# A change to a kernel

A Trainium2 kernel in Tile. Each change is traced through the code before it is run; then its result is given, and at the end why.

## The inputs

From the reference program:

~~~python
D_MODEL = 1024
BATCH = 1
SEQ = 512
DEPTH = 1
D_CONV = D_MODEL // 2
CONV_WIDTH = 31
GROUP_DIM = 64
N_HEADS = 8
N_KV_HEADS = 2
HEAD_DIM = 64
D_ATTN = N_HEADS * HEAD_DIM
D_KV = N_KV_HEADS * HEAD_DIM
WINDOW = 128
BLOCK = 128
D_IN = 2 * D_CONV + D_ATTN + 2 * D_KV
N_GROUPS = 4
EXPERTS_PER_GROUP = 8
N_EXPERTS = N_GROUPS * EXPERTS_PER_GROUP
TOP_K = 2
D_EXPERT = D_MODEL // 4
ALPHA = (2.0 * DEPTH) ** 0.25
BETA = (8.0 * DEPTH) ** -0.25
EPS = 1e-5
NEG_INF = -1e30
kernel_name = "hymba_conformer_swa_sink_hmoe_deepnorm_adaln"
_drawn_inputs = setup_inputs
def setup_inputs(seed: int = 0) -> dict:
    key = jax.random.key(seed)
    ks = jax.random.split(key, 32)
    L, D = DEPTH, D_MODEL
    nrm = lambda k, shp, s: jax.random.normal(k, shp, jnp.float32) * s
    col_scale = jnp.concatenate([
        jnp.full((2 * D_CONV,), BETA), jnp.ones((D_ATTN + D_KV,)), jnp.full((D_KV,), BETA)])
    return {
        "x": nrm(ks[0], (BATCH, SEQ, D), 1.0),
        "c": nrm(ks[1], (BATCH, D), 1.0),
        "w_ada": nrm(ks[2], (L, D, 6 * D), 0.5 * D ** -0.5),
        "b_ada": nrm(ks[3], (L, 6 * D), 0.02),
        "w_in": nrm(ks[4], (L, D, D_IN), D ** -0.5) * col_scale,
        "b_in": nrm(ks[5], (L, D_IN), 0.02),
        "conv_w": nrm(ks[6], (L, CONV_WIDTH, D_CONV), CONV_WIDTH ** -0.5),
        "conv_b": nrm(ks[7], (L, D_CONV), 0.02),
        "conv_ln_g": 1.0 + nrm(ks[8], (L, D_CONV), 0.02),
        "conv_ln_b": nrm(ks[9], (L, D_CONV), 0.02),
        "conv_out_g": 1.0 + nrm(ks[10], (L, D_CONV), 0.02),
        "sinks": nrm(ks[11], (L, N_HEADS), 0.5),
        "attn_out_g": 1.0 + nrm(ks[12], (L, D_ATTN), 0.02),
        "w_out": nrm(ks[13], (L, D_CONV + D_ATTN, D), (D_CONV + D_ATTN) ** -0.5 * BETA),
        "b_out": nrm(ks[14], (L, D), 0.02),
        "ln1_g": 1.0 + nrm(ks[15], (L, D), 0.02),
        "ln1_b": nrm(ks[16], (L, D), 0.02),
        "w_router_group": nrm(ks[17], (L, D, N_GROUPS), D ** -0.5),
        "b_router_group": nrm(ks[18], (L, N_GROUPS), 0.01),
        "w_router_expert": nrm(ks[19], (L, D, N_EXPERTS), D ** -0.5),
        "b_router_expert": nrm(ks[20], (L, N_EXPERTS), 0.01),
        "w_gate": nrm(ks[21], (L, N_EXPERTS, D, D_EXPERT), D ** -0.5 * BETA),
        "w_up": nrm(ks[22], (L, N_EXPERTS, D, D_EXPERT), D ** -0.5 * BETA),
        "w_down": nrm(ks[23], (L, N_EXPERTS, D_EXPERT, D), D_EXPERT ** -0.5 * BETA),
        "ln2_g": 1.0 + nrm(ks[24], (L, D), 0.02),
        "ln2_b": nrm(ks[25], (L, D), 0.02),
    }
def setup_inputs(seed=0):
    import zlib
    import numpy as np
    out = dict(_drawn_inputs(seed))
    spreads = {}
    factors = {'b_ada': 4.806,
     'b_in': 5.545,
     'conv_b': 7.882,
     'conv_ln_g': 8.0,
     'conv_ln_b': 8.0,
     'conv_out_g': 8.0,
     'sinks': 8.0,
     'attn_out_g': 8.0,
     'b_out': 8.0,
     'ln1_g': 2.848,
     'ln1_b': 2.85,
     'w_router_group': 4.556,
     'b_router_group': 8.0,
     'w_router_expert': 4.519,
     'b_router_expert': 8.0,
     'w_gate': 4.15,
     'w_up': 3.991,
     'w_down': 4.012,
     'ln2_g': 2.859,
     'ln2_b': 2.806}
    for name, (base, spread) in spreads.items():
        noise = np.random.default_rng([zlib.crc32(name.encode()), seed]).standard_normal(out[name].shape)
        drawn = base * np.exp(spread * noise) if base else spread * noise
        out[name] = __import__('jax').numpy.asarray(drawn.astype(out[name].dtype))
    for name, factor in factors.items():
        out[name] = (out[name] * factor).astype(out[name].dtype)
    return out
~~~

## The kernel

This version passes the check below. Parts that the changes do not touch are left out, as marked.

~~~python
from contextlib import ExitStack
import concourse.bass as bass
import concourse.tile as tile
from concourse import mybir
from concourse.masks import make_identity
from concourse._compat import with_exitstack
F32 = mybir.dt.float32
F32R = mybir.dt.float32r
BF = mybir.dt.bfloat16
F16 = mybir.dt.float16
I32 = mybir.dt.int32
U32 = mybir.dt.uint32
AF = mybir.ActivationFunctionType
ALU = mybir.AluOpType
ET = mybir.EngineType
AX = mybir.AxisListType
P = 128
SEQ = 512
D = 1024
NB = 4
KD = 8
NE = 32
FE = 256
DC = 512
TAPS = 31
ALPHA = 2.0 ** 0.25
EPS = 1e-5
BIGN = -1e30
NOSLOT = 4096.0
@with_exitstack
def hymba_block(ctx, tc, x, c, w_ada, b_ada, w_in, b_in, conv_w, conv_b, conv_ln_g, conv_ln_b,
                conv_out_g, sinks, attn_out_g, w_out, b_out, ln1_g, ln1_b, w_rg, b_rg, w_re, b_re,
                w_gate, w_up, w_down, ln2_g, ln2_b, out, dbg=None):
# ... lines 34 to 38 left out
    def pool(name, bufs=1, **kw):
        return ctx.enter_context(tc.tile_pool(name=name, bufs=bufs, **kw))
    cst = pool("cst")
# ... lines 42 to 44 left out
    ps1 = ExitStack()
# ... lines 46 to 50 left out
    pc1 = p1.enter_context(tc.tile_pool(name="cst1", bufs=1, side="right"))
    inp = ExitStack()
    pi = inp.enter_context(tc.tile_pool(name="inp", bufs=1, side="right"))
    def psA(name):
        return ps.tile([P, 512], F32, tag="A", name=name, bufs=4)
    def psB(name):
        return ps.tile([P, 512], F32, tag="B", name=name, bufs=2)
    def pstp(name):
        return ps.tile([P, 512], F32, tag="tp", name=name, bufs=2)
    def w4(name, dt=F32):
        return pr.tile([P, D], dt, tag="w4", name=name, bufs=4)
    def k2(name, dt=F32):
        return ph.tile([P, 512], dt, tag="k2", name=name, bufs=3)
    def bcast(ap, n):
        return bass.AP(tensor=ap.tensor, offset=ap.offset, ap=[[0, n]] + [list(a) for a in ap.ap])
    V, S, G = nc.vector, nc.scalar, nc.gpsimd
    class InOrder:
        def matmul(self, *a, **kw):
            return tc.keep_in_program_order(nc.tensor.matmul(*a, **kw))
        def transpose(self, *a, **kw):
            return tc.keep_in_program_order(nc.tensor.transpose(*a, **kw))
    T = InOrder()
# ... lines 73 to 93 left out
    xacc = cst.tile([P, NB, D], F32, name="xacc")
# ... lines 95 to 115 left out
    for key, src in (("bq", b_in[0, 1024:1536]), ("ag", attn_out_g[0])):
# ... lines 117 to 140 left out
    def load_ada0(i, h):
        def go(t):
            src = w_ada[4 * h * P:4 * (h + 1) * P, 0:2048].rearrange("(kk p) (v q n) -> p kk v q n", kk=4, v=2, q=4)
# ... lines 144 to 149 left out
    def load_in(c0, c1=None):
# ... lines 151 to 160 left out
    def load_quarter(i):
        cs = slice(i * 256, (i + 1) * 256)
# ... lines 163 to 177 left out
    ident = cst.tile([P, P], F32, name="ident")
# ... lines 179 to 192 left out
    onesb = pc1.tile([P, P], BF, name="onesb")
    V.memset(onesb, 1.0)
    triu = pc1.tile([P, P], BF, name="triu")
    G.affine_select(out=triu, in_=onesb, pattern=[[1, P]], compare_op=ALU.is_gt, fill=0.0,
                    base=0, channel_multiplier=-1)
    maskf = k2("maskf")[:, 0:256]
    V.memset(maskf, 0.0)
    G.affine_select(out=maskf[:, 0:128], in_=maskf[:, 0:128], pattern=[[1, P]],
                    compare_op=ALU.is_gt, fill=BIGN, base=0, channel_multiplier=-1)
    G.affine_select(out=maskf[:, 128:256], in_=maskf[:, 128:256], pattern=[[-1, P]],
                    compare_op=ALU.is_ge, fill=BIGN, base=0, channel_multiplier=1)
    maskb = pc1.tile([P, 256], BF, name="maskb")
    G.tensor_copy(maskb, maskf)
    iota1 = cst.tile([P, 800], F16, name="iota1")
    G.iota(iota1, pattern=[[1, 800]], base=0, channel_multiplier=0, allow_small_or_imprecise_dtypes=True)
    iota0 = pc1.tile([P, 32], F32, name="iota0")
    G.iota(iota0, pattern=[[1, 32]], base=0, channel_multiplier=0, allow_small_or_imprecise_dtypes=True)
# ... lines 210 to 216 left out
    tp = pstp("tp_stc")
# ... lines 218 to 227 left out
    col = pc1.tile([P, 64], F32, name="col")
# ... lines 229 to 232 left out
    def columns():
        tp = pstp("tp_stg")
        T.transpose(tp[:, 0:64], stg, ident[0:64, 0:64])
        V.tensor_copy(col, tp[:, 0:64])
        tp = pstp("tp_cw")
# ... lines 238 to 241 left out
    def x_t(k):
        tp = pstp("tp_x")
# ... lines 244 to 246 left out
    def ada0(acc, i, h):
        t = ck["a0", i, h].rearrange("p (kk n) -> p kk n", kk=4)
        for j in range(4):
            T.matmul(acc[j * 32:(j + 1) * 32, :], crep[:, 4 * h + j, :], t[:, j, :], start=h == 0, stop=h == 1,
                     tile_position=(0, j * 32))
# ... lines 252 to 254 left out
    def finish0(acc, i):
# ... lines 256 to 260 left out
        ks = slice(2 * i, 2 * i + 2)
# ... lines 262 to 277 left out
    units = []
# ... lines 279 to 286 left out
    def split(u, a):
# ... lines 288 to 291 left out
        for i, src in enumerate(srcs):
            cs = slice(i * w, (i + 1) * w)
# ... lines 294 to 299 left out
    def split4(u, i):
        src = units[u][1]()[0][:, 2 * i:2 * i + 2, :]
# ... lines 302 to 342 left out
    held = {}
    def post_ua(g, acc):
        held[g] = acc
    def post_ub(g, acc):
        sg = pm_.tile([P, 512], F32, tag="sg", name="sg", bufs=2)
        S.activation(sg, acc, AF.Sigmoid, bias=C("bu", 4 + g))
# ... lines 349 to 358 left out
        S.activation(kT, acc, AF.Identity, bias=C("bkv", 0))
    def post_v(acc):
        vT = pm_.tile([P, 512], F32, tag="sg", name="vT", bufs=2)
        S.activation(vT, acc, AF.Identity, bias=C("bkv", 1))
        held["v"] = vT
        RW.done()
    def v_t():
        tp = pstp("tp_v")
# ... lines 367 to 464 left out
    T = nc.tensor
# ... lines 466 to 481 left out
    pr0 = rws.enter_context(tc.tile_pool(name="rows0", bufs=1, side="right", reuse_waits="tile"))
    row = {}
    att = ExitStack()
    pa_ = att.enter_context(tc.tile_pool(name="att", bufs=1, reuse_waits="tile"))
# ... lines 486 to 500 left out
    def rstd(pm, nm, rt=None, bias=epst):
# ... lines 502 to 504 left out
        S.activation(rt, rt, AF.Exp, scale=-0.5)
# ... lines 506 to 512 left out
    def scores(b, h):
        k0, ks = keys(b)
# ... lines 515 to 524 left out
    def maxima(b, h):
# ... lines 526 to 529 left out
        nm, es, rs = st_[b, "s"]
        hs = slice(4 * h, 4 * h + 4)
# ... lines 532 to 536 left out
    def exponentials(b, h):
        k0 = keys(b)[0]
        nm, es, rs = st_[b, "s"]
# ... lines 540 to 545 left out
    def denominators(b):
        nm, es, rs = st_[b, "s"]
        V.tensor_add(rs, rs, es)
        V.scalar_tensor_tensor(rs, rs, EPS, rs, op0=ALU.mult, op1=ALU.mult)
    def weights_t(b):
        k0 = keys(b)[0]
        ex = st_[b, "ex"]
        for kt in range(k0, 2):
            for s in range(2):
                tp = pstp("tp_p")
# ... lines 556 to 627 left out
    Yd = dram.tile([2 * SEQ, D], F32, name="Yd")
# ... lines 629 to 656 left out
    for i, src in enumerate((flat[1, 1024:2048], ln1_b[0])):
# ... lines 658 to 665 left out
    V.tensor_scalar(sc2, sc2, 1.0, None, op0=ALU.add)
# ... lines 667 to 701 left out
    row["lg"] = pr0.tile([P, D], F32, tag="rw", name="rlg")
    nc.sync.dma_start(row["lg"], bcast(ln1_g[0], P))
    S.activation(row["lg"], row["lg"], AF.Copy, scale=ALPHA)
    wo = [ck["wo", i // 2][:, (i % 2) * D:(i % 2 + 1) * D].rearrange("p (c k) -> p c k", k=KD) for i in range(KD)]
    pr = rws.enter_context(tc.tile_pool(name="rows", bufs=1, side="right", reuse_waits="tile"))
    slots = [grp[0], grp[1]]
    W = {}
    loads = [(q, i) for q in range(8) for i in range(6)]
    nld = [0]
    def load_group(t, q, i, eng=None):
        eng = eng or nc.sync
        if i < 4:
            t = t.rearrange("p (j m k f) -> p j m (k f)", j=4, m=2, k=2)
            for m, w in enumerate((w_gate, w_up)):
# ... lines 716 to 723 left out
    def emit_loads(upto):
        while nld[0] < min(upto, len(loads)):
            q, i = loads[nld[0]]
            W[q, i] = load_group(slots[nld[0] % NG], q, i)
            nld[0] += 1
    emit_loads(2)
    xhd = dram.tile([SEQ, D], F32, name="xhd")
    Aall = pc1.tile([P, NB, 32], BF, name="Aall")
    def small(nm, n, dt=F32):
        return pr.tile([P, n], dt, tag=f"s_{nm}{n}", name=nm, bufs=2 if nm in ("mv", "ve", "nmr", "st", "dd") else 1)
    sx = {}
    def oproj(b, hf, mids={}):
        if hf == 0:
            sx[b, "st"] = small("st", 12)
            sx[b, "xh"] = pr.tile([P, D], F32, name=f"xh{b}")
        po = psA("po")
        for i, k in enumerate([4, 5, 6, 7, 0, 1, 2, 3]):
# ... lines 741 to 744 left out
        xv = sx[b, "xh"].rearrange("t (k p) -> t p k", p=P)[:, :, 4 * hf:4 * hf + 4]
        tv = xacc[:, b, :].rearrange("t (p k) -> t p k", k=KD)[:, :, 4 * hf:4 * hf + 4]
        V.tensor_tensor(xv, po.rearrange("t (c k) -> t c k", k=4), tv, op=ALU.add)
        V.bn_stats(sx[b, "st"][:, hf * 6:(hf + 1) * 6], sx[b, "xh"][:, hf * 512:(hf + 1) * 512])
    def moments(b):
# ... lines 750 to 752 left out
        V.tensor_scalar(ve, mv[:, 1:2], EPS / ALPHA ** 2, None, op0=ALU.add)
        rst = small(f"rst{b}", 1)
        G.tensor_tensor(rst, ve, mhalf, op=ALU.pow)
        nmr = small("nmr", 1)
        V.scalar_tensor_tensor(nmr, mv[:, 0:1], -1.0, rst, op0=ALU.mult, op1=ALU.mult)
        lgb = small(f"lgb{b}", 40)
        V.scalar_tensor_tensor(lgb, csb, nmr, brb, op0=ALU.mult, op1=ALU.add)
        sx[b, "n"] = rst, nmr, lgb
    def normal(b):
        xh = sx[b, "xh"]
        S.activation(xh, xh, AF.Identity, bias=sx[b, "n"][1], scale=sx[b, "n"][0])
        nc.sync.dma_start(xhd[b * P:(b + 1) * P, :], xh)
    def residual1(b):
        tv = xacc[:, b, :].rearrange("t (p k) -> t p k", k=KD)
        G.tensor_tensor(tv, sx[b, "xh"].rearrange("t (k p) -> t p k", p=P),
                        row["lg"].rearrange("t (p k) -> t p k", k=KD), op=ALU.mult)
    def transposed(b, hf):
        xh = sx[b, "xh"]
        if hf == 0:
            sx[b, "xhT"] = pr.tile([P, KD, P], F32, tag="xhT", name="xhT")
        tp = pstp("tp_h")
        for q in range(4):
            T.transpose(tp[:, q * P:(q + 1) * P], xh[:, (4 * hf + q) * P:(4 * hf + q + 1) * P], ident)
        S.copy(sx[b, "xhT"][:, 4 * hf:4 * hf + 4, :].rearrange("p k t -> p (k t)"), tp)
    def logits(b, ks=range(KD)):
        for k in ks:
            T.matmul(pls[:, b, :], sx[b, "xhT"][:, k, :], wr[:, k, :], start=k == 0, stop=k == KD - 1)
    rt_ = {}
    def choose(bs):
# ... lines 782 to 784 left out
        for i, b in enumerate(bs):
            V.scalar_tensor_tensor(lg[:, i, :], pls[:, b, :], sx[b, "n"][0], sx[b, "n"][2], op0=ALU.mult, op1=ALU.add)
# ... lines 787 to 795 left out
        V.tensor_tensor(om, iota0[:, None, 0:4].to_broadcast([P, n, 4]), gf[:, :, None].to_broadcast([P, n, 4]),
                        op=ALU.not_equal)
        em = small("em", 32 * n).rearrange("p (b c) -> p b c", b=n)
        for i in range(n):
            V.scalar_tensor_tensor(em[:, i, :].rearrange("p (g e) -> p g e", g=4),
                                   om[:, i, :, None].to_broadcast([P, 4, 8]), BIGN,
                                   lg[:, i, 8:40].rearrange("p (g e) -> p g e", g=4), op0=ALU.mult, op1=ALU.add)
# ... lines 803 to 811 left out
        V.tensor_tensor(E, iota0[:, None, :].to_broadcast([P, 2 * n, 32]), ef[:, :, None].to_broadcast([P, 2 * n, 32]),
                        op=ALU.is_equal)
        Ev = E.rearrange("p (b k) e -> p b k e", k=2)
        V.tensor_add(Aall[:, b0:b0 + n, :], Ev[:, :, 0, :], Ev[:, :, 1, :])
        dd = small("dd", 6 * n).rearrange("p (b c) -> p b c", b=n)
        V.tensor_sub(dd[:, :, 0:4], lg[:, :, 0:4], g8[:, :, 0:1].to_broadcast([P, n, 4]))
        V.tensor_sub(dd[:, :, 4:6], e8[:, :, 0:2], e8[:, :, 0:1].to_broadcast([P, n, 2]))
        rt_[b0] = dd
    def exps(b):
        S.activation(rt_[b], rt_[b], AF.Exp)
    def rank(bs):
        for b in bs:
            T.matmul(prk[:, b, :], triu, Aall[:, b, :], start=True, stop=b == 0, skip_group_check=True)
            for bb in range(b):
                T.matmul(prk[:, b, :], onesb, Aall[:, bb, :], start=False, stop=bb == b - 1, skip_group_check=True)
    def first_slots(bs):
# ... lines 828 to 832 left out
        rt = k2("rt")[:, 0:64 * n].rearrange("p (b k e) -> p b k e", b=n, k=2)
        V.tensor_mul(rt, Ev, prk[:, b0:b0 + n, None, :].to_broadcast([P, n, 2, 32]))
        V.tensor_reduce(rk, rt.rearrange("p b k e -> p (b k) e"), axis=AX.X, op=ALU.add)
        R = R32[:, 2 * b0:2 * (b0 + n), :]
        V.tensor_tensor(R, iota0[:, None, :].to_broadcast([P, 2 * n, 32]), rk[:, :, None].to_broadcast([P, 2 * n, 32]),
                        op=ALU.is_equal)
        Lt = Ltok[:, 2 * b0:2 * (b0 + n), :]
        V.tensor_tensor(Lt, E, s4[:, b0:b0 + n, :, 0].rearrange("p b k -> p (b k)")[:, :, None]
                        .to_broadcast([P, 2 * n, 32]), op=ALU.mult)
    def slots0(bs):
        for b in bs:
            for k in range(2):
                c = 2 * b + k
                for j in range(4):
                    T.matmul(psl[j * 32:(j + 1) * 32, 0:8], R32[:, c, :], Ltok[:, c, 8 * j:8 * j + 8],
                             start=c == 0, stop=c == 7, tile_position=(0, j * 32), skip_group_check=True)
    def gates(bs):
# ... lines 850 to 853 left out
        V.tensor_reduce(gs, dd[:, :, 0:4], axis=AX.X, op=ALU.add)
        es = small("es", n)
        V.tensor_reduce(es, dd[:, :, 4:6], axis=AX.X, op=ALU.add)
# ... lines 857 to 859 left out
        V.tensor_mul(w2, dd[:, :, 4:6], es[:, :, None].to_broadcast([P, n, 2]))
        V.tensor_copy(s4[:, b0:b0 + n, :, 1].bitcast(F32R), w2)
        V.tensor_sub(s4[:, b0:b0 + n, :, 2], w2, s4[:, b0:b0 + n, :, 1])
    def tables(b):
        L = pr.tile([P, 2, 32], F32, tag="L", name="L", bufs=2)
        V.tensor_tensor(L, Eall[:, 2 * b:2 * b + 2, :], s4[:, b, :, 3:4].to_broadcast([P, 2, 32]), op=ALU.mult)
        def products():
            for k in range(2):
                c = 2 * b + k
                for j in range(4):
                    T.matmul(psl[j * 32:(j + 1) * 32, 8:16], R32[:, c, :], L[:, k, 8 * j:8 * j + 8],
                             start=False, stop=c == 7, tile_position=(0, j * 32), skip_group_check=True)
        return products
    def first_rows(bs):
        n = len(bs)
        cs = slice(2 * bs[0], 2 * (bs[0] + n))
# ... lines 876 to 878 left out
        o2 = k2("o2")[:, 0:256 * n].rearrange("p (c j r) -> p c j r", j=4, r=32)
        V.tensor_tensor(o2, Eall[:, cs, :].rearrange("p c (j q) -> p c j q", q=8)[:, :, :, 0:1].to_broadcast([P, 2 * n, 4, 32]),
                        R32[:, cs, None, :].to_broadcast([P, 2 * n, 4, 32]), op=ALU.mult)
        ov = o2.rearrange("p (b k) j r -> p b k (j r)", k=2)
        V.tensor_add(OH[:, bs[0]:bs[0] + n, :], ov[:, :, 0, :], ov[:, :, 1, :])
    def gather0(b, ks=range(KD)):
        for k in ks:
            T.matmul(xg0[k // 4][:, (k % 4) * P:(k % 4 + 1) * P], sx[b, "xh"][:, k * P:(k + 1) * P], OH[:, b, :],
                     start=b == 0 and k % 4 == 0, stop=b == NB - 1, skip_group_check=True)
    rtt = pc1.tile([P, D], F32, tag="bm", name="rtt")
    OH = rtt[:, 0:512].rearrange("p (b s) -> p b s", b=NB)
# ... lines 890 to 892 left out
    rkall = pr.tile([P, 2 * NB], F32, name="rkall")
    oproj(0, 0)
    att_out(2)
    psm = psB("psm")
    prk = psm[:, 0:128].rearrange("p (b e) -> p b e", b=NB)
    pcn = psm[:, 128:160]
    pls = psm[:, 192:352].rearrange("p (b c) -> p b c", b=NB)
# ... lines 900 to 907 left out
    def tabs(b):
        if b >= 0:
            slots0([b])
            done[b]()
    for b in range(1, NB):
        if b > 1:
            gates([b - 2])
            done[b - 2] = tables(b - 2)
        oproj(b, 0, {3: lambda: (transposed(b - 1, 1), weights_t(3) if b == 1 else None),
                     6: lambda: (logits(b - 1), normal(b - 1), residual1(b - 1))})
        if b == 1:
            values(3)
        choose([b - 1])
        exps(b - 1)
        oproj(b, 1, {1: lambda: tabs(b - 2), 4: lambda: transposed(b, 0), 6: lambda: (
            rank([b - 1]), first_slots([b - 1]), first_rows([b - 1]), logits(b, range(4)) if b == NB - 1 else None)})
        if b == 1:
            att_rms(3)
            att_out(3)
            att.close()
            mid.close()
            ringB = pool("ringB", reuse_waits="tile")
            slots += [ringB.tile([P, 4096], F32, name=f"grpB{i}") for i in range(NGB)]
            emit_loads(len(slots))
            psl = psA("psl")[:, 0:32]
        moments(b)
    xg0 = [psA("xg0"), psA("xg1")]
    gather0(0, range(4))
    transposed(3, 1)
    gather0(0, range(4, KD))
    logits(3, range(4, KD))
    normal(3)
    choose([3])
    gather0(1)
    gather0(2, range(4))
    rank([3])
    gather0(2, range(4, KD))
    exps(3)
    S.preload_act_table_set("silu_and_others")
    first_slots([3])
    first_rows([3])
    gates([2])
    gather0(3)
    xt0 = cst.tile([P, KD, P], F32, name="xt0")
    for k in range(KD):
        src = xg0[k // 4][:, (k % 4) * P:(k % 4 + 1) * P]
        if k < 4:
            V.tensor_scalar(xt0[:, k, :], src, Gc[:, k:k + 1], Bc[:, k:k + 1], op0=ALU.mult, op1=ALU.add)
        else:
            S.activation(xt0[:, k, :], src, AF.Identity, bias=Bc[:, k:k + 1], scale=Gc[:, k:k + 1])
# ... lines 958 to 968 stand in the diff
        V.scalar_tensor_tensor(kf, pcn, lim, kf, op0=ALU.is_gt, op1=ALU.add)
    X = cst.tile([P, 5, 8], F32, name="X")
# ... lines 971 to 1066 stand in the diff
    slots += [ringC.tile([P, 4096], F32, name=f"grpC{i}") for i in range(NGC)]
# ... lines 1068 to 1077 stand in the diff
                             bounds_check=SEQ - 1, oob_is_err=False)
# ... lines 1079 to 1104 stand in the diff
                k = 4 * hf + q
                if q % 2:
                    S.activation(xt[:, k, :], tp[:, q * P:(q + 1) * P], AF.Identity, bias=Bc[:, k:k + 1],
                                 scale=Gc[:, k:k + 1])
                else:
# ... lines 1110 to 1161 stand in the diff
        with tc.If(value(56, ENG + [ET.SP], NU) > 2):
            for q in range(8):
                n = value(q, ENG + [ET.SP], NU)
                for g in range(2, NU):
# ... lines 1166 to 1221 stand in the diff
    def residual(b, n):
# ... lines 1223 to 1251 stand in the diff
        return fsm[:, nfs[0] - n:nfs[0]]
    def f_add(b, n):
# ... lines 1254 to 1272 stand in the diff
        mv = f_small(2)
        V.bn_aggr(mv, st)
# ... lines 1275 to 1285 stand in the diff
            V.scalar_tensor_tensor(t[:, fs], pcs[b][n], mv[:, 0:1], ln2r[:, 0, fs], op0=ALU.subtract, op1=ALU.mult)
        if b < NB - 1:
# ... lines 1288 to 1293 stand in the diff
                V.scalar_tensor_tensor(t[:, fs], t[:, fs], rst, ln2r[:, 1, fs], op0=ALU.mult, op1=ALU.add)
                nc.sync.dma_start(out[b * P:(b + 1) * P, fs], t[:, fs])
TCK = dict(schedule_with_timeline_sim=True)
NPT = 12
VF = (4,) * 8 + (4, 3) * 5 + (0, 0)
PF = (2, 3) * 8 + (2, 2, 2, 2)
WARM = (512, 256, 512)
UB = 3
UM = 0
NGB = 3
# ... lines 1304 to 1310 stand in the diff
_OUTS = [((1, 512, 1024), 'float32')]
def kernel(**inputs):
    import numpy as _np
    import concourse.bacc as _bacc
    from concourse.bass_utils import run_bass_kernel_spmd as _run
    nc = _bacc.Bacc("TRN2", target_bir_lowering=False, num_devices=1)
    arrays, args = {}, []
    for name in _INS:
        a = _np.ascontiguousarray(inputs[name])
        arrays[f"in_{name}_dram"] = a
        args.append(nc.dram_tensor(f"in_{name}_dram", a.shape, mybir.dt.from_np(a.dtype), kind="ExternalInput").ap())
    for i, (shape, dtype) in enumerate(_OUTS):
        dt = mybir.dt.from_np(_np.dtype(dtype))
        args.append(nc.dram_tensor(f"out_{i}_dram", shape, dt, kind="ExternalOutput").ap())
    with tile.TileContext(nc, **TCK) as tc:
        hymba_block(tc, *args)
    r = _run(nc, [arrays], core_ids=[0])
    return r.results[0]["out_0_dram"]
~~~

## The check

Each version is built for the chip and then run in the instruction-level simulator with its race detector on. The run must end, and the outputs must be finite and agree with the reference within bounds. A version can fail by a data race, a semaphore race, a deadlock, NaN or inf, wrong values, a read of memory that it has not written, or a refusal by the build. The simulator fills memory that was never written with NaN and refuses most reads of bytes that still belong to an earlier tile. Tile gives a tile its slot at its first write; tiles of one tag take their slots in the order in which the code first writes them, while other ready work may be reordered; a deadlock over slots is found when the kernel is built.

## Change 1, to the kernel above

~~~diff
--- before.py
+++ after.py
@@ -958,11 +958,39 @@
     slots += grp[2:]
     emit_loads(len(slots))
     residual1(3)
-    for b in range(NB):
-        T.matmul(pcn, onesb, Aall[:, b, :], start=b == 0, stop=b == NB - 1, skip_group_check=True)
     done[2] = tables(2)
     gates([3])
     done[3] = tables(3)
+    gu0 = psA("gu0")
+    def gate_up0(ks):
+        for k in ks:
+            for j in range(4):
+                T.matmul(gu0[j * 32:(j + 1) * 32, :], xt0[:, k, j * 32:(j + 1) * 32], W[0, k // 2][:, j, :, k % 2, :],
+                         start=k == 0, stop=k == KD - 1, tile_position=(0, j * 32))
+    gate_up0(range(2))
+    tabs(2)
+    tabs(3)
+    for b in range(NB):
+        T.matmul(pcn, onesb, Aall[:, b, :], start=b == 0, stop=b == NB - 1, skip_group_check=True)
+    gate_up0(range(2, KD))
+    NS = 72
+    tk = cst.tile([P, NS], F32, name="tk")
+    gt = cst.tile([P, NS], F32, name="gt")
+    idg = cst.tile([P, NS], I32, name="idg")
+    ids = cst.tile([P, NS], I32, name="ids")
+    ixf = cst.tile([P, NS], F32, name="ixf")
+    def index(c0, c1):
+        cs = slice(c0, c1)
+        n = c1 - c0
+        ix = ixf[:, 0:n]
+        V.tensor_scalar(ix, tk[:, cs], 0.0, NOSLOT, op0=ALU.is_equal, op1=ALU.mult)
+        V.scalar_tensor_tensor(ix, tk[:, cs], -1.0, ix, op0=ALU.add, op1=ALU.add)
+        V.tensor_copy(ids[:, cs], ix)
+        V.tensor_scalar(tk[:, cs], ix, SEQ - 0.5, -float(SEQ), op0=ALU.is_gt, op1=ALU.mult)
+        V.tensor_add(tk[:, cs], tk[:, cs], ix)
+        V.tensor_copy(idg[:, cs], tk[:, cs])
+    V.tensor_copy(tk[:, 0:8], psl[:, 0:8])
+    index(0, 8)
     kf = cst.tile([P, 32], F32, name="kf")
     V.tensor_scalar(kf, pcn, 32.5, None, op0=ALU.is_gt)
     for lim in (160.5, 288.5, 416.5):
@@ -971,96 +999,17 @@
     V.memset(X[:, 0, :], 0.0)
     for j in range(4):
         V.tensor_add(X[:, j + 1, :], X[:, j, :], kf[:, 8 * j:8 * j + 8])
-    cnt = cst.tile([P, 57], I32, name="cnt")
-    lf = cst.tile([P, 57], F32, name="lf")
-    V.tensor_copy(lf[:, 0:8], X[:, 4, :])
-    V.tensor_reduce(lf[:, 56:57], X[:, 4, :], axis=AX.X, op=ALU.max)
-    for g in range(NU):
-        lg_ = lf[:, 8 + 8 * g:16 + 8 * g]
-        V.tensor_scalar(lg_, X[:, 1, :], g + 0.5, None, op0=ALU.is_lt)
-        for j in (2, 3):
-            V.scalar_tensor_tensor(lg_, X[:, j, :], g + 0.5, lg_, op0=ALU.is_lt, op1=ALU.add)
-    V.tensor_copy(cnt, lf)
     xe_ = k2("xe")[:, 0:256].rearrange("p (c e) -> p c e", c=8)
     V.tensor_mul(xe_, Eall, X[:, 0:4, :].rearrange("p j q -> p (j q)")[:, None, :].to_broadcast([P, 8, 32]))
-    rq = pr.tile([P, 8], F32, name="rq")
+    rq = cst.tile([P, 8], F32, name="rq")
     V.tensor_reduce(rq, xe_, axis=AX.X, op=ALU.add)
     V.scalar_tensor_tensor(rq, rkall, 31.5, rq, op0=ALU.is_gt, op1=ALU.mult)
     V.scalar_tensor_tensor(rq, rq, 128.0, rkall, op0=ALU.mult, op1=ALU.add)
-    Eq = pr.tile([P, 8, 8], F32, name="Eq")
+    Eq = k2("Eq")[:, 0:64].rearrange("p (c q) -> p c q", c=8)
     V.tensor_reduce(Eq, Eall.rearrange("p c (j q) -> p c q j", j=4), axis=AX.X, op=ALU.add)
-    Lq = pr.tile([P, 8, 4, 8], F32R, name="Lq")
+    Lq = cst.tile([P, 8, 4, 8], F32R, name="Lq")
     V.tensor_tensor(Lq, Eq[:, :, None, :].to_broadcast([P, 8, 4, 8]),
                     s4.rearrange("p b k a -> p (b k) a")[:, :, :, None].to_broadcast([P, 8, 4, 8]), op=ALU.mult)
-    ptab = psB("ptab")
-    def unit_table(c):
-        R, R2 = k2("R", F32R), k2("R2", F32R)[:, 0:256]
-        V.tensor_scalar(R, iota1[:, 32:544], rq[:, c:c + 1], None, op0=ALU.is_equal)
-        V.tensor_scalar(R2, iota1[:, 544:800], rq[:, c:c + 1], None, op0=ALU.is_equal)
-        L = Lq[:, c].rearrange("p a q -> p (a q)")
-        T.matmul(ptab[0:32, :], L, R, start=c == 0, stop=c == 7, skip_group_check=True)
-        T.matmul(ptab[32:64, 0:256], L.bitcast(F32), R2.bitcast(F32), start=c == 0, stop=c == 7, tile_position=(0, 32),
-                 skip_group_check=True)
-    gu0 = psA("gu0")
-    def gate_up0(ks):
-        for k in ks:
-            for j in range(4):
-                T.matmul(gu0[j * 32:(j + 1) * 32, :], xt0[:, k, j * 32:(j + 1) * 32], W[0, k // 2][:, j, :, k % 2, :],
-                         start=k == 0, stop=k == KD - 1, tile_position=(0, j * 32))
-    ENG = [ET.PE, ET.Activation, ET.DVE, ET.Pool]
-    def value(c, engines, most):
-        return nc.values_load(cnt[0:1, c:c + 1], min_val=0, max_val=most, engines=engines,
-                              skip_runtime_bounds_check_because="counts of 512 tokens")
-    gate_up0(range(2))
-    tabs(2)
-    tabs(3)
-    gate_up0(range(2, 4))
-    NS = 72
-    tk = cst.tile([P, NS], F32, name="tk")
-    gt = cst.tile([P, NS], F32, name="gt")
-    idg = cst.tile([P, NS], I32, name="idg")
-    ids = cst.tile([P, NS], I32, name="ids")
-    ixf = k2("ixf")[:, 0:2 * NS].rearrange("p (i s) -> p i s", i=2)
-    def index(c0, c1):
-        cs = slice(c0, c1)
-        V.tensor_scalar(ixf[:, 0, cs], tk[:, cs], 0.0, NOSLOT, op0=ALU.is_equal, op1=ALU.mult)
-        V.scalar_tensor_tensor(ixf[:, 0, cs], tk[:, cs], -1.0, ixf[:, 0, cs], op0=ALU.add, op1=ALU.add)
-        V.tensor_copy(ids[:, cs], ixf[:, 0, cs])
-        V.tensor_scalar(ixf[:, 1, cs], tk[:, cs], SEQ + 0.5, -float(SEQ), op0=ALU.is_gt, op1=ALU.mult)
-        V.tensor_add(tk[:, cs], tk[:, cs], ixf[:, 1, cs])
-        V.tensor_add(ixf[:, 0, cs], ixf[:, 0, cs], ixf[:, 1, cs])
-        V.tensor_copy(idg[:, cs], ixf[:, 0, cs])
-    V.tensor_copy(tk[:, 0:8], psl[:, 0:8])
-    V.tensor_copy(gt[:, 0:8], psl[:, 8:16])
-    index(0, 8)
-    gate_up0(range(4, 6))
-    for c in range(8):
-        unit_table(c)
-        if c == 3:
-            gate_up0(range(6, KD))
-    tab = k2("tab")[0:64]
-    V.tensor_copy(tab[:, 0:256], ptab[0:64, 0:256])
-    S.copy(tab[0:32, 256:512], ptab[0:32, 256:512])
-    psx = pstp("tp_sx")
-    for g in range(4):
-        n = 64 if g < 2 else 32
-        T.transpose(psx[:, g * 64:g * 64 + n], tab[0:n, g * P:(g + 1) * P], ident[0:n, 0:n])
-    a0 = k2("a0")[:, 0:FE]
-    S.activation(a0, gu0[:, 0:FE], AF.Silu)
-    V.tensor_mul(a0, a0, gu0[:, FE:2 * FE])
-    xsl = k2("xsl")[:, 0:256].rearrange("p (g a q) -> p g a q", g=8, a=4)
-    V.memset(xsl[:, 6:8], 0.0)
-    for h, n in ((0, 4), (1, 2)):
-        V.tensor_copy(xsl[:, 4 * h:4 * h + n].rearrange("p g a q -> p g (a q)"),
-                      psx[:, 0:256].rearrange("p (g h c) -> p h g c", h=2, c=32)[:, h, 0:n, :])
-    V.tensor_copy(tk[:, 8:NS].rearrange("p (g q) -> p g q", q=8), xsl[:, :, 0, :])
-    index(8, NS)
-    V.tensor_add(gt[:, 8:NS].rearrange("p (g q) -> p g q", q=8), xsl[:, :, 1, :], xsl[:, :, 2, :])
-    at0 = cst.tile([P, 2, P], F32, name="at0")
-    tp = pstp("tp_a0")
-    for k in range(2):
-        T.transpose(tp[:, k * P:(k + 1) * P], a0[:, k * P:(k + 1) * P], ident)
-        V.tensor_copy(at0[:, k, :], tp[:, k * P:(k + 1) * P])
     rws.close()
     p1.close()
     ringC = pool("ringC", side="right", reuse_waits="tile")
@@ -1068,10 +1017,9 @@
     assert len(slots) == NG
     mg = pool("mg", side="right", reuse_waits="tile")
     mo = pool("mo", side="right", reuse_waits="tile")
+    emit_loads(NG)
     xgb = mg.tile([P, D], F32, name="xgb")
     xgx = [mg.tile([P, D], F32, name=f"xgx{i}") for i in range(2)]
-    for t in [xgb] + xgx:
-        G.memset(t, 0.0)
     def gather(col, t):
         G.indirect_dma_start(out=t, out_offset=None, in_=xhd,
                              in_offset=bass.IndirectOffsetOnAxis(ap=idg[:, col:col + 1], axis=0),
@@ -1079,26 +1027,83 @@
     def scatter(col, t):
         G.indirect_dma_start(out=Yd, out_offset=bass.IndirectOffsetOnAxis(ap=ids[:, col:col + 1], axis=0),
                              in_=t, in_offset=None, bounds_check=2 * SEQ - 1, oob_is_err=False)
+    G.memset(xgb, 0.0)
     gather(1, xgb)
-    for g in range(2):
-        gather(8 + 8 * g, xgx[g])
-    ps1.close()
-    pe = pool("pe", space=bass.MemoryType.PSUM, reuse_waits="tile")
-    def psR(name):
-        return pe.tile([P, 512], F32, tag="r", name=name, bufs=7)
-    def spread(r, n):
-        pb = psR("pb")
+    for t in xgx:
+        G.memset(t, 0.0)
+    g2r = mo.tile([P, D], F32, name="g2r")
+    def spread(pb, r, n):
         for j in range(4):
             i = 8 * r + 4 * n + j
             T.matmul(pb[:, j * P:(j + 1) * P], ident[0:16, i:i + 1].to_broadcast([16, P]), rws4, start=j == 0, stop=j == 3,
                      skip_group_check=True)
         return pb
-    g2r = mo.tile([P, D], F32, name="g2r")
-    emit_loads(NG)
-    def to_xt(xg, nm="x"):
-        xt = xt0 if nm == "b" else mo.tile([P, KD, P], F32, tag="xtx", name="xtx", bufs=2)
+    def ab(name):
+        return mo.tile([P, FE], F32, tag="ab", name=name, bufs=3)
+    for n in range(2):
+        S.copy(g2r[:, n * 512:(n + 1) * 512], spread(pstp("pb"), 0, n))
+    a0 = ab("a0")
+    S.activation(a0, gu0[:, 0:FE], AF.Silu)
+    V.tensor_mul(a0, a0, gu0[:, FE:2 * FE])
+    at0 = mo.tile([P, 2, P], F32, tag="atb", name="at0")
+    tp = pstp("tp_a0")
+    for k in range(2):
+        T.transpose(tp[:, k * P:(k + 1) * P], a0[:, k * P:(k + 1) * P], ident)
+        V.tensor_copy(at0[:, k, :], tp[:, k * P:(k + 1) * P])
+    V.tensor_copy(gt[:, 0:8], psl[:, 8:16])
+    py0 = [psA("py0") for n in range(2)]
+    for n in range(2):
+        for k in range(2):
+            for j in range(4):
+                T.matmul(py0[n][j * 32:(j + 1) * 32, :], at0[:, k, j * 32:(j + 1) * 32],
+                         W[0, 4 + k][:, j, n * 512:(n + 1) * 512], start=k == 0, stop=k == 1, tile_position=(0, j * 32))
+    ptab = psB("ptab")
+    def unit_table(c):
+        R = mo.tile([P, D], F32, tag="ys", name="R", bufs=2).bitcast(F32R)[:, 0:768]
+        V.tensor_scalar(R, iota1[:, 32:800], rq[:, c:c + 1], None, op0=ALU.is_equal)
+        L = Lq[:, c].rearrange("p a q -> p (a q)")
+        T.matmul(ptab[0:32, :], L, R[:, 0:512], start=c == 0, stop=c == 7, skip_group_check=True)
+        T.matmul(ptab[32:64, 0:256], L.bitcast(F32), R[:, 512:768].bitcast(F32), start=c == 0, stop=c == 7,
+                 tile_position=(0, 32), skip_group_check=True)
+    for c in range(8):
+        unit_table(c)
+    cnt = cst.tile([P, 57], I32, name="cnt")
+    lf = mo.tile([P, D], F32, tag="xtx", name="lf", bufs=2)
+    V.tensor_copy(lf[:, 0:8], X[:, 4, :])
+    V.tensor_reduce(lf[:, 56:57], X[:, 4, :], axis=AX.X, op=ALU.max)
+    l3 = lf[:, 64:64 + 144]
+    V.tensor_tensor(l3.rearrange("p (g j q) -> p g j q", g=NU, j=3), X[:, None, 1:4, :].to_broadcast([P, NU, 3, 8]),
+                    iota1[:, 0:NU, None, None].to_broadcast([P, NU, 3, 8]), op=ALU.is_le)
+    V.tensor_reduce(lf[:, 8:56].rearrange("p (g q) -> p g q", q=8), l3.rearrange("p (g j q) -> p g q j", g=NU, j=3),
+                    axis=AX.X, op=ALU.add)
+    V.tensor_copy(cnt, lf[:, 0:57])
+    tab = mo.tile([P, D], F32, tag="xtx", name="tab", bufs=2)[0:64, 0:512]
+    V.tensor_copy(tab[:, 0:256], ptab[0:64, 0:256])
+    S.copy(tab[0:32, 256:512], ptab[0:32, 256:512])
+    psx = pstp("tp_sx")
+    for g in range(4):
+        n = 64 if g < 2 else 32
+        T.transpose(psx[:, g * 64:g * 64 + n], tab[0:n, g * P:(g + 1) * P], ident[0:n, 0:n])
+    V.memset(tk[:, 56:72], 0.0)
+    pv_ = psx[:, 0:256].rearrange("p (g h a q) -> p h g a q", h=2, a=4, q=8)
+    for h, n in ((0, 4), (1, 2)):
+        cs = slice(8 + 32 * h, 8 + 32 * h + 8 * n)
+        V.tensor_copy(tk[:, cs].rearrange("p (g q) -> p g q", q=8), pv_[:, h, 0:n, 0, :])
+    index(8, NS)
+    for h, n in ((0, 4), (1, 2)):
+        cs = slice(8 + 32 * h, 8 + 32 * h + 8 * n)
+        gv = gt[:, cs].rearrange("p (g q) -> p g q", q=8)
+        V.tensor_copy(gv, pv_[:, h, 0:n, 1, :])
+        V.tensor_add(gv, gv, pv_[:, h, 0:n, 2, :])
+    for g in range(2):
+        gather(8 + 8 * g, xgx[g])
+    ENG = [ET.PE, ET.Activation, ET.DVE, ET.Pool]
+    def value(c, engines, most):
+        return nc.values_load(cnt[0:1, c:c + 1], min_val=0, max_val=most, engines=engines,
+                              skip_runtime_bounds_check_because="counts of 512 tokens")
+    def to_xt(xg, ps_, xt):
         for hf in range(2):
-            tp = psR("tp_g")
+            tp = ps_("tp_g")
             for q in range(4):
                 T.transpose(tp[:, q * P:(q + 1) * P], xg[:, (4 * hf + q) * P:(4 * hf + q + 1) * P], ident)
             for q in range(4):
@@ -1110,52 +1115,60 @@
                     V.tensor_scalar(xt[:, k, :], tp[:, q * P:(q + 1) * P], Gc[:, k:k + 1], Bc[:, k:k + 1],
                                     op0=ALU.mult, op1=ALU.add)
         return xt
-    def act_t(gu, at):
-        a = mo.tile([P, FE], F32, tag="ab", name="ab", bufs=2)
-        tp = psR("tp_a")
+    def unit_xt(xg, ps_):
+        return to_xt(xg, ps_, mo.tile([P, D], F32, tag="xtx", name="xtx", bufs=2).rearrange("p (k n) -> p k n", k=KD))
+    def scaled(pys, gate, ys=None):
+        if ys is None:
+            ys = mo.tile([P, D], F32, tag="ys", name="ys", bufs=2)
+        for n in range(2):
+            fs = slice(n * 512, (n + 1) * 512)
+            V.scalar_tensor_tensor(ys[:, fs], pys[n], gate, g2r[:, fs], op0=ALU.mult, op1=ALU.mult)
+        return ys
+    scatter(0, scaled(py0, gt[:, 0:1]))
+    to_xt(xgb, pstp, xt0)
+    gather(2, xgb)
+    xu = unit_xt(xgx[0], pstp)
+    gather(8 + 1, xgx[0])
+    ps1.close()
+    pe = pool("pe", space=bass.MemoryType.PSUM, reuse_waits="tile")
+    def psR(name):
+        return pe.tile([P, 512], F32, tag="r", name=name, bufs=7)
+    def act(gu):
+        a = ab("ab")
         for h in range(2):
             hs = slice(h * P, (h + 1) * P)
             S.activation(a[:, hs], gu[:, h * P:(h + 1) * P], AF.Silu)
             V.tensor_mul(a[:, hs], a[:, hs], gu[:, FE + h * P:FE + (h + 1) * P])
-        return a, tp
-    def act_t2(a, tp, at):
+        return a
+    def act_t(a, tag):
+        at = mo.tile([P, 2, P], F32, tag=tag, name=tag)
+        tp = psR("tp_a")
         for k in range(2):
             T.transpose(tp[:, k * P:(k + 1) * P], a[:, k * P:(k + 1) * P], ident)
             V.tensor_copy(at[:, k, :], tp[:, k * P:(k + 1) * P])
-    def scaled(pys, gate):
-        ys = mo.tile([P, D], F32, tag="ys", name="ys", bufs=2)
-        for n in range(2):
-            fs = slice(n * 512, (n + 1) * 512)
-            V.scalar_tensor_tensor(ys[:, fs], pys[n], gate, g2r[:, fs], op0=ALU.mult, op1=ALU.mult)
-        return ys
-    def unit(q, g, w, xg):
-        col = 8 + 8 * g + q
-        lane = value(col, [ET.PE], 3)
-        xt = to_xt(xg)
+        return at
+    def lane_of(q, g):
+        return value(8 + 8 * g + q, [ET.PE], 3)
+    def unit_up(q, g, w, lane, xt):
         gu = psR("gu")
         for k in range(KD):
             T.matmul(gu, xt[:, k, :], w(q, k // 2)[:, bass.ds(lane, 1), :, k % 2, :].rearrange("p o m f -> p (o m) f"),
                      start=k == 0, stop=k == KD - 1)
-        at = mo.tile([P, 2, P], F32, tag="at", name="at")
-        act_t2(*act_t(gu, at), at)
+        return act(gu)
+    def unit_down(q, g, w, lane, a):
+        col = 8 + 8 * g + q
+        at = act_t(a, "at")
         pys = [psR("py") for n in range(2)]
         for k in range(2):
             wk = w(q, 4 + k)[:, bass.ds(lane, 1), :].rearrange("p o n -> p (o n)")
             for n in range(2):
                 T.matmul(pys[n], at[:, k, :], wk[:, n * 512:(n + 1) * 512], start=k == 0, stop=k == 1)
         scatter(col, scaled(pys, gt[:, col:col + 1]))
-    def units(q):
-        n = nq[q]
-        w = lambda q, i: W[q, i]
-        with tc.If(n > 0):
-            unit(q, 0, w, xgx[0])
-            with tc.If(n > 1):
-                unit(q, 1, w, xgx[1])
     def rest():
         nw = [0]
         def w(q, i):
             if (q, i) not in got:
-                t = slots[(len(loads) + nw[0] % 2) % NG]
+                t = slots[(len(loads) - 6 + nw[0] % 2) % NG]
                 nw[0] += 1
                 got[q, i] = load_group(t, q, i, S)
             return got[q, i]
@@ -1166,56 +1179,23 @@
                     got = {}
                     with tc.If(n > g):
                         gather(8 + 8 * g + q, xgx[g % 2])
-                        unit(q, g, w, xgx[g % 2])
-    def base(q, xt):
-        last = q == 7
-        gu = pe.tile([P, 512], F32, name="gub") if q else gu0
-        def gate_up(ks):
-            for k in ks:
-                for j in range(4):
-                    T.matmul(gu[j * 32:(j + 1) * 32, :], xt[:, k, j * 32:(j + 1) * 32], W[q, k // 2][:, j, :, k % 2, :],
-                             start=k == 0, stop=k == KD - 1, tile_position=(0, j * 32))
-        def down(py, n, ks):
-            for k in ks:
-                for j in range(4):
-                    T.matmul(py[j * 32:(j + 1) * 32, :], at[:, k, j * 32:(j + 1) * 32],
-                             W[q, 4 + k][:, j, n * 512:(n + 1) * 512], start=k == 0, stop=k == 1,
-                             tile_position=(0, j * 32))
-        if q == 0:
-            at = at0
-            for n in range(2):
-                S.copy(g2r[:, n * 512:(n + 1) * 512], spread(0, n))
-        else:
-            gate_up(range(KD))
-            at = mo.tile([P, 2, P], F32, name="atb")
-            a = act_t(gu, at)
-        if q and not last:
-            nxt = to_xt(xgb, "b")
-            gather(q + 2, xgb) if q < 6 else None
-        if q:
-            act_t2(*a, at)
-        if last:
-            oh = mo.tile([P, SEQ], F32, name="oh")
-            V.tensor_scalar(oh, iota1[:, 0:SEQ], 1.0, tk[:, q:q + 1], op0=ALU.add, op1=ALU.is_equal)
-            for n in range(2):
-                pb = spread(1, n)
-                for b in range(NB):
-                    xv = xacc[:, b, n * 512:(n + 1) * 512]
-                    V.scalar_tensor_tensor(xv, pb, ALPHA, xv, op0=ALU.mult, op1=ALU.add)
-            for b in range(NRES):
-                gathered(b)
-            nxt = [[residual(b, n) for n in range(2)] for b in range(NRES)]
+                        lane = lane_of(q, g)
+                        unit_down(q, g, w, lane, unit_up(q, g, w, lane, unit_xt(xgx[g % 2], psR)))
+    def base_up(q):
+        gu = pe.tile([P, 512], F32, name="gub")
+        for k in range(KD):
+            for j in range(4):
+                T.matmul(gu[j * 32:(j + 1) * 32, :], xt0[:, k, j * 32:(j + 1) * 32], W[q, k // 2][:, j, :, k % 2, :],
+                         start=k == 0, stop=k == KD - 1, tile_position=(0, j * 32))
+        return act(gu)
+    def base_down(q, at):
         pys = [psR("py") for n in range(2)]
-        for k, n in ((0, 0), (1, 0), (0, 1), (1, 1)) if last else ((0, 0), (0, 1), (1, 0), (1, 1)):
-            down(pys[n], n, [k])
-        ys = scaled(pys, gt[:, q:q + 1])
-        if last:
-            return nxt, oh, ys
-        scatter(q, ys)
-        if q == 0:
-            nxt = to_xt(xgb, "b")
-            gather(2, xgb)
-        return nxt
+        for k, n in ((0, 0), (0, 1), (1, 0), (1, 1)):
+            for j in range(4):
+                T.matmul(pys[n][j * 32:(j + 1) * 32, :], at[:, k, j * 32:(j + 1) * 32],
+                         W[q, 4 + k][:, j, n * 512:(n + 1) * 512], start=k == 0, stop=k == 1,
+                         tile_position=(0, j * 32))
+        return pys
     def gathered(b):
         for k in range(2):
             V.tensor_add(xacc[:, b, :], xacc[:, b, :], yv[k][:, b, :])
@@ -1223,29 +1203,62 @@
         pc = psR("pc")
         T.matmul(pc, ident, xacc[:, b, n * 512:(n + 1) * 512], start=True, stop=False, skip_group_check=True)
         return pc
-    nq = {}
+    def shift1():
+        for n in range(2):
+            pb = spread(psR("pb"), 1, n)
+            for b in range(NB):
+                xv = xacc[:, b, n * 512:(n + 1) * 512]
+                V.scalar_tensor_tensor(xv, pb, ALPHA, xv, op0=ALU.mult, op1=ALU.add)
     ln2r = slots[(len(loads) + 2) % NG][:, 0:2 * D].rearrange("p (i n) -> p i n", i=2)
-    xt = xt0
+    got_w = lambda q, i: W[q, i]
     for q in range(8):
-        nq[q] = value(q, ENG, NU)
-        if q == 7:
-            units(q)
-            rest()
-            yv = []
-            for k in range(2):
-                yv.append(slots[(len(loads) + k) % NG].rearrange("p (b n) -> p b n", b=NB))
-            for b in range(NB):
-                for k in range(2):
-                    nc.sync.dma_start(yv[k][:, b, :], Yd[k * SEQ + b * P:k * SEQ + (b + 1) * P, :])
-            for i, src in enumerate((ln2_g[0], ln2_b[0])):
-                nc.sync.dma_start(ln2r[:, i, :], bcast(src, P))
-        xt = base(q, xt)
-        if q < 7:
-            units(q)
-            for g in range(2):
-                gather(8 + 8 * g + q + 1, xgx[g])
-            emit_loads(NG + 6 * (q + 1))
-    fsm = mo.tile([P, FE], F32, tag="ab", name="fsm", bufs=2)
+        last = q == 7
+        n = value(q, ENG, NU)
+        lane = [lane_of(q, g) for g in range(2)]
+        if q:
+            a = base_up(q)
+        u = {}
+        with tc.If(n > 0):
+            u[0] = unit_up(q, 0, got_w, lane[0], xu)
+            with tc.If(n > 1):
+                u[1] = unit_up(q, 1, got_w, lane[1], unit_xt(xgx[1], psR))
+        emit_loads(NG + 6 * q + 4)
+        if not last:
+            gather(8 + 8 + q + 1, xgx[1])
+            if q:
+                to_xt(xgb, psR, xt0)
+                if q < 6:
+                    gather(q + 2, xgb)
+        if q:
+            at = act_t(a, "atb")
+        if q and not last:
+            xu = unit_xt(xgx[0], psR)
+            if q < 6:
+                gather(8 + q + 2, xgx[0])
+        if q:
+            ys = scaled(base_down(q, at), gt[:, q:q + 1], xt0.rearrange("p k n -> p (k n)") if last else None)
+            if not last:
+                scatter(q, ys)
+        with tc.If(n > 0):
+            unit_down(q, 0, got_w, lane[0], u[0])
+            with tc.If(n > 1):
+                unit_down(q, 1, got_w, lane[1], u[1])
+        emit_loads(NG + 6 * q + 6)
+        if q == 0:
+            xu = unit_xt(xgx[0], psR)
+            gather(8 + 2, xgx[0])
+        if q == 3:
+            shift1()
+    oh = xgb[:, 0:SEQ]
+    V.tensor_scalar(oh, iota1[:, 0:SEQ], tk[:, 7:8], None, op0=ALU.is_equal)
+    rest()
+    yv = [slots[(len(loads) + k) % NG].rearrange("p (b n) -> p b n", b=NB) for k in range(2)]
+    for b in range(NB):
+        for k in range(2):
+            nc.sync.dma_start(yv[k][:, b, :], Yd[k * SEQ + b * P:k * SEQ + (b + 1) * P, :])
+    for i, src in enumerate((ln2_g[0], ln2_b[0])):
+        nc.sync.dma_start(ln2r[:, i, :], bcast(src, P))
+    fsm = ab("fsm")
     nfs = [0]
     def f_small(n):
         nfs[0] += n
@@ -1254,19 +1267,17 @@
         fs = slice(n * 512, (n + 1) * 512)
         G.tensor_tensor(xacc[:, b, fs], xacc[:, b, fs], ln2r[:, 1, fs], op=ALU.add)
         nc.sync.dma_start(out[b * P:(b + 1) * P, fs], xacc[:, b, fs])
-    pcs, oh, ys = xt
-    def total(b, n):
-        T.matmul(pcs[b][n], oh[:, b * P:(b + 1) * P], ys[:, n * 512:(n + 1) * 512], start=False, stop=True,
-                 skip_group_check=True)
-    for b in range(NRES):
+    pcs = {}
+    def total(b):
+        gathered(b)
+        pcs[b] = [residual(b, n) for n in range(2)]
         for n in range(2):
-            total(b, n)
+            T.matmul(pcs[b][n], oh[:, b * P:(b + 1) * P], ys[:, n * 512:(n + 1) * 512], start=False, stop=True,
+                     skip_group_check=True)
+    total(0)
     for b in range(NB):
-        if b >= NRES:
-            gathered(b)
-            pcs.append([residual(b, n) for n in range(2)])
-            for n in range(2):
-                total(b, n)
+        if b < NB - 1:
+            total(b + 1)
         st = f_small(12)
         for n in range(2):
             V.bn_stats(st[:, n * 6:(n + 1) * 6], pcs[b][n])
@@ -1275,11 +1286,7 @@
         ve = f_small(1)
         V.tensor_scalar(ve, mv[:, 1:2], EPS, None, op0=ALU.add)
         rst = f_small(1)
-        if b:
-            f_add(b - 1, 0)
         G.tensor_tensor(rst, ve, mhalf, op=ALU.pow)
-        if b:
-            f_add(b - 1, 1)
         t = xacc[:, b, :]
         for n in range(2):
             fs = slice(n * 512, (n + 1) * 512)
@@ -1288,6 +1295,7 @@
             for n in range(2):
                 fs = slice(n * 512, (n + 1) * 512)
                 S.activation(t[:, fs], t[:, fs], AF.Copy, scale=rst)
+                f_add(b, n)
         else:
             for n in range(2):
                 fs = slice(n * 512, (n + 1) * 512)
@@ -1304,7 +1312,6 @@
 NGC = 2
 NG = 4 + NGB + NGC
 NU = 6
-NRES = 2
 _INS = ['x', 'c', 'w_ada', 'b_ada', 'w_in', 'b_in', 'conv_w', 'conv_b', 'conv_ln_g', 'conv_ln_b',
         'conv_out_g', 'sinks', 'attn_out_g', 'w_out', 'b_out', 'ln1_g', 'ln1_b', 'w_router_group',
         'b_router_group', 'w_router_expert', 'b_router_expert', 'w_gate', 'w_up', 'w_down', 'ln2_g', 'ln2_b']
~~~

### Trace

1. The diff in order.
   - The `pcn` matmuls move behind `tabs(2)` and `tabs(3)`. `gu0` and `gate_up0` move up.
   - `index` uses one `ixf` in `cst` and leaves `tk` zero-based. `rq` and `Lq` move to `cst`, and `Eq` to a `k2` tile.
   - The unit table, `cnt`, `tab`, `a0` and `at0` move behind `rws.close()`, and base 0's down product moves up, ahead of `ps1.close()` and the loop. They take `mo` tags `ys`, `xtx`, `ab`, `atb` and PSUM tags A, B, tp.
   - `units` and `base` split into up and down halves, with `xu`, `u[0]` and `u[1]` held between them. `emit_loads` gets two calls per trip.
   - `rest` runs after base 7 and takes other ring slots. `shift1` runs at `q == 3`. `oh` lives in `xgb`, and the last `ys` in `xt0`.
   - In the tail, `total(b)` runs one block ahead and `f_add(b, n)` directly follows its scaling.

2. Does the later `pcn` group destroy a group in `psm`? Its first matmul has `start=True`, which clears bits over the bank, not data (the Trainium skill's PSUM page). `prk` and `pls` groups are complete by then, and `psl` is an A tile. Data survives. `kf` reads `pcn` after the moved matmuls.

3. Does `tk` still mean the same to each reader? Token 5, choice 0 gives 6: `ix` = 5, `ids` = 5, `tk` = 5, `idg` = 5. Choice 1 gives 518: `ix` = 517 > 511.5, so `tk` = `idg` = 5. An empty slot gives 4096 - 1 = 4095, and `idg` = 3583, both beyond the bounds checks. The old `oh` compared `iota1 + 1` with a one-based `tk`; the new one compares `iota1` (0..511) with a zero-based `tk`. These agree.

4. Is the second `index` covered? `tk[:, 8:40]` and `tk[:, 40:56]` come from `pv_`, and 56:72 from the memset. `ixf[:, 0:64]` fits in 72. `psx` column is 64g + 32h + 8a + q. h=0 reads g 0..3, h=1 reads g 0..1, exactly the transposed parts (64 rows for g < 2, else 32). `gt` is filled to column 55, and the highest `col` is 8 + 40 + 7 = 55. Each `gv` operation has one PSUM input, legal for VectorE.

5. `lf`: the old count was X[j] < g + 0.5 for j = 1, 2, 3; the new one is X[j] <= g, identical on integers. `l3` has 6·3·8 = 144 columns at 64..207. Columns 0:8, 8:56 and 56 are written before `V.tensor_copy(cnt, lf[:, 0:57])`. The lane is at most 3, as `value(..., 3)` states.

6. Does anything in the closed pools get read later? `rkall`, `Eall` and `s4` are used before `rws.close()`; afterwards come `Lq`, `rq`, `X`, `iota1`, `ident` in `cst`. `rws4` was read after the closes before too. `R` is written as F32R, 768 wide: iota 32..543 for the first 512 and 544..799 for the remaining 256, the old ranges.

7. PSUM slots before `ps1.close()`. Tag A has 4: `psl`, two `xg0`, `gu0`; the two `py0` take the slots of `xg0`, whose readers fill `xt0` earlier. Tag B holds `psm` and `ptab`. Tag tp has 2 for pb, pb, `tp_a0`, `psx`, then `tp_g`, each evacuated before the second next. In `pe`, 7 plus `gub` make 8 banks. The tail holds `pcs[b]` and `pcs[b+1]`, four banks.

8. `mo` slots. `xtx` (2): `lf`, `tab`, `xu`; in a trip `xu` holds one and the `xgx[1]` version the other, both finished in the first If before the next `xu`. `ab` (3): trip 1 holds `a`, `u[0]`, `u[1]`; `a` ends at `act_t(a, "atb")`, the others at `unit_down`, before trip 2's `a`. `at` and `atb` are separate tags. Could the same If condition differ between up and down? Both test the same register value `n`, so `u[0]` is read only if written. No cycle of slots appears.

9. Gather trips. Before the loop `xgb` holds column 1, converted into `xt0`, then column 2 is gathered. q=1: `base_up` reads column 1's `xt0`, then `to_xt` takes 2, and column 3 is gathered. q=5 gathers 7, and q=6 converts it. `xgx[0]`: column 8 goes to `xu`, then 9; the end of q=0 converts 9 and gathers 10; q=1 converts 10 and gathers 11; q=5 gathers 15 and q=6 converts it. `xgx[1]`: 16 for q=0, 16+q+1 after it, last 23. All match `col`. Memsets precede the first gathers, so skipped rows stay finite.

10. Ring: NG = 9. Load m replaces m - 9. `emit_loads(NG + 6q + 4)` issues through 12 + 6q, replacing at most 6q + 3, the last up weight of q, after both up passes. The second call replaces 6q + 5, after `unit_down`. q=0 starts with 0..8, q=1 with up to 14 where 11 is needed, and q=7 has all 48. `W[0, 4]` and `W[0, 5]` are loads 4 and 5, issued while seven slots existed.

11. `rest` takes slots (42 + 0 or 1) % 9 = 6 and 7, holding `W[7, 0]` and `W[7, 1]`, finished after trip 7. `yv` takes 3 and 4, `ln2r` 5: disjoint. Each unit loads six pieces, so the parity repeats, and two pieces alternate as in the up loop. The `Yd` reads follow every scatter in code order, and Tile tracks that tile.

12. Is the last `ys` or `oh` overwritten? `xt0` is read by `base_up(7)`, then written by `scaled`; the tracked write-after-read orders them. No later `to_xt` targets it, since `rest` uses `xtx`. `oh` follows q=6's read of `xgb`, and `rest` gathers only into `xgx`. `shift1` adds a term to `xacc` early; the remaining changes are additions until `residual` reads it. For b < 3, `f_add` comes once, after the scaling.

13. Space: `cst` loses `lf` (228 B) and `at0` (1024 B) and gains `rq` 32, `Lq` 1024, `ixf` 288: about 64 B more after rounding. `pr` loses about 1.3 KiB. `mo` goes from 26 KiB to 4 + 3 + 1 + 8 + 8 + 1 = 25 KiB. The unseen early-phase total would have to lie within 64 B of the limit to fail.

14. No step leads to a failure. The riskiest new access is `u[0]` and `u[1]`, written in one If and read in a later one; `with tc.If(n > 0)` on the same value and three `ab` slots close it. The next is the ring reuse by the early `emit_loads(NG + 6 * q + 4)`, closed by the count in step 10. The forecast is a pass, with a little doubt about tiles that cross If blocks.

Verdict before the run: it passes the check (chance of passing: 82 in 100).

### Result

The version passed the check. It also gave the right result on a Trainium2 chip.

## Why change 1 passed

A near version deadlocked:

~~~text
DeadlockException: Deadlock detected!
Tile ys_4165 (needed by I-4152, BassTileConditionalBlock from kernel.py::1238) is waiting for a slot of tag 'ys' (without tag= or offset=, a tile's tag is its name) of pool 'mo' (bufs=2); only 1 of that tag's slots is held (by ys_4149), but this control-flow block can't start until as many are free as its body uses.
If the tiles on a line above must be live at the same time, raise bufs= for their tag or give some of them another tag.
  line 1328, in kernel: with tile.TileContext(nc, **TCK) as tc:
~~~

From that version to this one (the hunks that bear on the fault; 3 others are left out):

~~~diff
--- before.py
+++ after.py
@@ -1118,6 +1118,7 @@
     def unit_xt(xg, ps_):
         return to_xt(xg, ps_, mo.tile([P, D], F32, tag="xtx", name="xtx", bufs=2).rearrange("p (k n) -> p k n", k=KD))
-    def scaled(pys, gate):
-        ys = mo.tile([P, D], F32, tag="ys", name="ys", bufs=2)
+    def scaled(pys, gate, ys=None):
+        if ys is None:
+            ys = mo.tile([P, D], F32, tag="ys", name="ys", bufs=2)
         for n in range(2):
             fs = slice(n * 512, (n + 1) * 512)
@@ -1233,11 +1237,11 @@
                 gather(8 + q + 2, xgx[0])
         if q:
-            ys = scaled(base_down(q, at), gt[:, q:q + 1])
+            ys = scaled(base_down(q, at), gt[:, q:q + 1], xt0.rearrange("p k n -> p (k n)") if last else None)
             if not last:
                 scatter(q, ys)
         with tc.If(n > 0):
-            unit_down(q, 0, got_w, *u[0])
+            unit_down(q, 0, got_w, lane[0], u[0])
             with tc.If(n > 1):
-                unit_down(q, 1, got_w, *u[1])
+                unit_down(q, 1, got_w, lane[1], u[1])
         emit_loads(NG + 6 * q + 6)
         if q == 0:
@@ -1246,5 +1250,5 @@
         if q == 3:
             shift1()
-    oh = mo.tile([P, D], F32, tag="xtx", name="oh", bufs=2)[:, 0:SEQ]
+    oh = xgb[:, 0:SEQ]
     V.tensor_scalar(oh, iota1[:, 0:SEQ], tk[:, 7:8], None, op0=ALU.is_equal)
     rest()
~~~

The easiest place to break was the last base result. At `q == 7`, `ys` is not scattered. Its last readers are the matmuls in `total`, which come after the second `with tc.If(n > 0)` and after `rest()`. Tag `ys` has `bufs=2`, and the second If calls `unit_down` twice, each taking a `ys` tile through `scaled`.

The near version also took the last `ys` from that tag. Its message says that only one slot is held, by `ys_4149`, but that the block cannot start until as many are free as its body uses. The body uses two, one is free, and the holder is released only by code behind the block. That rule comes from the message. The message places the block at line 1238, which in the near version is the second `with tc.If(n > 0):` of the loop. It does not name the trip, but only at `q == 7` does `ys` go unscattered before that If.

Here `xt0.rearrange("p k n -> p (k n)") if last else None` and `if ys is None:` keep the last result out of the tag. Earlier trips scatter `ys` before the If, so their slots can be freed. `base_up(7)` is the last reader of `xt0` as activations, and no later `to_xt` writes it.

`oh = xgb[:, 0:SEQ]` likewise keeps a long-lived tile out of tag `xtx`, which the outer If in `rest` uses repeatedly. That second deadlock is not run.

The trace in hindsight. The forecast was right, but no step counts the slots that decide the near case. Step 8 comes closest: it counts `xtx` and `ab` and ends "No cycle of slots appears" without counting `ys`. Step 12 asks only whether the last `ys` is overwritten; its answer about `xt0` holds, but it does not see why `xt0` is used.

Step 10 is false in "are loads 4 and 5, issued while seven slots existed". `grp[0]`, `grp[1]` and three `ringB` tiles make five slots, and `emit_loads(len(slots))` then issues loads 2 to 4. Only load 5 waits for seven. The ring result is unchanged.

The result settles the doubt about `u[0]` crossing If blocks, and the space doubt of step 13, which rested on left-out lines.

To carry over: when a tile stays live across a Tile If block whose body does not use it, count that tag's slots held by tiles the body does not use plus all the slots the block's body uses, nested Ifs included, against `bufs`, above all on the last loop trip, where the tile's usual release is skipped.
